# A change to a kernel

A Trainium2 kernel in raw Bass. Each change is traced through the code before it is run; then its result is given, and at the end why.

## The inputs

From the reference program:

~~~python
D_MODEL = 1024
BATCH = 1
SEQ = 512
DEPTH = 2
MLA_HEADS = 8
MLA_NOPE = 64
MLA_ROPE = 32
MLA_V = 64
Q_LORA = 256
KV_LORA = 256
DIFF_HEADS = 4
DIFF_D = 64
D_FF = 4 * D_MODEL
MLA_WIDTH = MLA_HEADS * MLA_V
DIFF_WIDTH = DIFF_HEADS * 2 * DIFF_D
D_MIX = MLA_WIDTH + DIFF_WIDTH
OFF_CQ = 0
OFF_CKV = OFF_CQ + Q_LORA
OFF_KR = OFF_CKV + KV_LORA
OFF_DQ = OFF_KR + MLA_ROPE
OFF_DK = OFF_DQ + DIFF_HEADS * 2 * DIFF_D
OFF_DV = OFF_DK + DIFF_HEADS * 2 * DIFF_D
P_IN = OFF_DV + DIFF_HEADS * 2 * DIFF_D
Q_BLOCK = 128
ROPE_THETA = 10000.0
EPS = 1e-6
SUBLN_EPS = 1e-5
kernel_name = "hybrid_mla_diffattn_alibi_encoder"
_drawn_inputs = setup_inputs
def setup_inputs(seed: int = 0) -> dict:
    key = jax.random.key(seed)
    ks = jax.random.split(key, 18)
    f32 = jnp.float32
    L = DEPTH
    def w(k, shape, fan_in):
        return jax.random.normal(k, shape, f32) * (fan_in ** -0.5)
    def gain(k, shape):
        return 1.0 + 0.01 * jax.random.normal(k, shape, f32)
    return {
        "x": jax.random.normal(ks[0], (BATCH, SEQ, D_MODEL), f32),
        "w_in": w(ks[1], (L, D_MODEL, P_IN), D_MODEL),
        "g_mix": gain(ks[2], (L, D_MODEL)),
        "g_q": gain(ks[3], (L, Q_LORA)),
        "g_kv": gain(ks[4], (L, KV_LORA)),
        "w_uq": w(ks[5], (L, Q_LORA, MLA_HEADS * (MLA_NOPE + MLA_ROPE)), Q_LORA),
        "w_ukv": w(ks[6], (L, KV_LORA, MLA_HEADS * (MLA_NOPE + MLA_V)), KV_LORA),
        "lam_q1": 0.1 * jax.random.normal(ks[7], (L, DIFF_D), f32),
        "lam_k1": 0.1 * jax.random.normal(ks[8], (L, DIFF_D), f32),
        "lam_q2": 0.1 * jax.random.normal(ks[9], (L, DIFF_D), f32),
        "lam_k2": 0.1 * jax.random.normal(ks[10], (L, DIFF_D), f32),
        "g_sub": gain(ks[11], (L, 2 * DIFF_D)),
        "w_out": w(ks[12], (L, D_MIX, D_MODEL), D_MIX),
        "g_mlp": gain(ks[13], (L, D_MODEL)),
        "w_up": w(ks[14], (L, D_MODEL, D_FF), D_MODEL),
        "w_down": w(ks[15], (L, D_FF, D_MODEL), D_FF),
        "g_final": gain(ks[16], (D_MODEL,)),
    }
def setup_inputs(seed=0):
    import zlib
    import numpy as np
    out = dict(_drawn_inputs(seed))
    spreads = {}
    factors = {'g_mix': 5.301,
     'g_q': 8.0,
     'g_kv': 8.0,
     'lam_q2': 4.606,
     'g_sub': 26.975,
     'g_mlp': 5.051,
     'g_final': 32.244}
    for name, (base, spread) in spreads.items():
        noise = np.random.default_rng([zlib.crc32(name.encode()), seed]).standard_normal(out[name].shape)
        drawn = base * np.exp(spread * noise) if base else spread * noise
        out[name] = __import__('jax').numpy.asarray(drawn.astype(out[name].dtype))
    for name, factor in factors.items():
        out[name] = (out[name] * factor).astype(out[name].dtype)
    return out
~~~

## The kernel

This version passes the check below. Parts that the changes do not touch are left out, as marked.

~~~python
import math
from contextlib import ExitStack
import concourse.bass as bass
from concourse import mybir
F32 = mybir.dt.float32
F32R = mybir.dt.float32r
ALU = mybir.AluOpType
ACT = mybir.ActivationFunctionType
AX_X = mybir.AxisListType.X
P = 128
SEQ, D_MODEL, DEPTH = 512, 1024, 2
KD = D_MODEL // P
TT = SEQ // P
MLA_HEADS, NOPE, ROPE, MLA_V = 8, 64, 32, 64
LORA = 256
KC = LORA // P
DIFF_HEADS, DIFF_D = 4, 64
D_FF = 4 * D_MODEL
QK = NOPE + ROPE
DIFF_W = DIFF_HEADS * 2 * DIFF_D
OFF_CQ, OFF_CKV, OFF_KR = 0, LORA, 2 * LORA
OFF_DQ = OFF_KR + ROPE
OFF_DK = OFF_DQ + DIFF_W
OFF_DV = OFF_DK + DIFF_W
P_IN = OFF_DV + DIFF_W
EPS, SUBLN_EPS = 1e-6, 1e-5
ROPE_THETA = 10000.0
FC = 4
CHUNKS = D_FF // (FC * P)
BLK = 1024
# ... lines 31 to 36 left out
G_MIX, G_MLP = 0, DEPTH * KD
# ... lines 38 to 40 left out
G_SUB = G_KV + DEPTH * KC
G_ROWS = G_SUB + DEPTH
# ... lines 43 to 46 left out
LATENT_USES = ["cq0", "cq1", "ckv0", "ckv1", "kr"]
HEAD_USES = [f"{d}{g}" for g in range(DIFF_HEADS) for d in ("dk", "dq")]
# ... lines 49 to 54 left out
        for use in (f"dk{g}", f"dq{g}"):
# ... lines 56 to 58 left out
    for use, n in (("q0", 9), ("kp0", 11), ("v0", 12), ("v1", 13), ("q1", 15), ("v2", 16), ("v3", 18)):
# ... lines 60 to 79 left out
HALVES = list(range(KD // 2, KD)) + list(range(KD // 2))
# ... lines 81 to 90 left out
USES = EARLY_USES + OUTM_USES + MLP_USES
USE = {u: k for k, u in enumerate(USES)}
BANK = {}
# ... lines 94 to 96 left out
        BANK[u] = banks[k % len(banks)]
NTH = {}
BANK_USES = [0] * 4
# ... lines 100 to 102 left out
MISC = ["mix_c", "mix_b", "q_c", "q_b", "kv_c", "kv_b"]
# ... lines 104 to 106 left out
MISC_AT = {m: k for k, m in enumerate(MISC)}
BLOCKS = [(u, 0) for u in LATENT_USES] + [("dv", b) for b in range(TT)] + [(u, 0) for u in HEAD_USES]
# ... lines 109 to 112 left out
BLOCK_AT = {b: k for k, b in enumerate(BLOCKS)}
NBLK = len(BLOCKS)
STAGES = 2
RING = 4
SLOTS = RING + 1
OUTD_AT, OUTM_AT = BLOCK_AT[("outd", 0)], BLOCK_AT[("outm", 2)]
SLOT = [b % RING if b < OUTD_AT else
# ... lines 120 to 122 left out
STAGE = [b % STAGES for b in range(NBLK)]
assert (NBLK - OUTM_AT) % RING == 0
assert SLOT[BLOCK_AT[("ukv", 0)]] == RING - 1
def previous(b, slots=SLOT):
    before = [a for a in range(b) if slots[a] == slots[b]]
    if before:
        return before[-1]
    return max(a for a in range(NBLK) if slots[a] == slots[b]) - NBLK
CHAIN = 3
def trunk(nc, x, w_in, g_mix, g_q, g_kv, w_uq, w_ukv, lam_q1, lam_k1, lam_q2, lam_k2,
# ... lines 133 to 141 left out
    u_hi = place("u_hi", [P, KD, SEQ], F32R)
# ... lines 143 to 157 left out
    xin = place("xin", [P, TT, D_MODEL], F32, region)
# ... lines 159 to 162 left out
    stage = place("stage", [P, STAGES, BLK], F32)
    w_at = at_byte[0]
    w_hi = place("w_hi", [P, SLOTS, BLK], F32R)
# ... lines 166 to 179 left out
    ident = place("ident", [P, P], F32)
# ... lines 181 to 185 left out
    g_rows = place("g_rows", [P, P], F32, region + 16 * kb)
    g_cols = place("g_cols", [P, G_ROWS], F32)
    gsl = place("gsl", [P, DEPTH], F32)
    lam_r = place("lam_r", [4, 2, DIFF_D], F32, region + 17 * kb)
    lam_s = place("lam_s", [4, 4], F32)
    lam_b = place("lam_b", [P, DEPTH], F32)
    nmx = place("nmx", [P, 6], F32)
    rsum = place("rsum", [P, 6], F32)
    coefs = place("coefs", [P, 6], F32)
    tabq = consts[:, C_TABQ:C_TABQ + SEQ]
    tabk = consts[:, C_TABK:C_TABK + SEQ]
    sign = consts[0:4, C_SIGN:C_SIGN + DEPTH]
# ... lines 198 to 203 stand in the diff
            sem = ctx.enter_context(nc.semaphore(name))
            per_layer[id(sem)] = per
            counters.append(sem)
            return sem
        def once(name):
            return ctx.enter_context(nc.semaphore(name))
        stage_full = [once(f"stage_full{s}") for s in range(STAGES)]
        w_hi_made, w_lo_made = counter("w_hi_made", NBLK), counter("w_lo_made", NBLK)
        proj_done = counter("proj_done", len(USES))
        bank_free = [counter(f"bank{b}_free", BANK_USES[b]) for b in range(4)]
        misc_done, misc_free = counter("misc_done", len(MISC)), counter("misc_free", len(MISC))
        u_hi_made, u_lo_made = counter("u_hi_made", 2 * KD), counter("u_lo_made", 2 * KD)
        sq_ready, ss_acc = counter("sq_ready", 2 * KD + 2 * KC), counter("ss_acc", 2 * KD + 2 * KC)
# ... lines 217 to 222 left out
        v_hi_made, k_hi_made = counter("v_hi_made", TT), counter("k_hi_made", MLA_HEADS)
        q_hi_made, q_lo_made = (counter(n, MLA_HEADS) for n in ("q_hi_made", "q_lo_made"))
        sc_done, sc_free = (counter(n, 2 * DSTEPS + MSTEPS) for n in ("sc_done", "sc_free"))
        mx_ready, e_ready = counter("mx_ready", MSTEPS), counter("e_ready", 2 * DSTEPS)
        coef_ready, t1_ready, w_ready = counter("coef_ready", STEPS), counter("t1_ready", DSTEPS), counter("w_ready", DSTEPS)
        p_ready = counter("p_ready", MSTEPS)
        tr_done, pt_hi_made, pt_lo_made = (counter(n, STEPS) for n in ("tr_done", "pt_hi_made", "pt_lo_made"))
        o_half = counter("o_half", MLA_HEADS)
        o_hi_made, o_lo_made = counter("o_hi_made", KD), counter("o_lo_made", KD)
        hid_f, hid_hi_made, hid_lo_made = (counter(n, CHUNKS * FC) for n in ("hid_f", "hid_hi_made", "hid_lo_made"))
        chain_done = counter("chain_done", CHAIN)
# ... lines 234 to 239 stand in the diff
            return (l + 1) * per_layer[id(sem)] + k
        def freed(use):
            return bank_free[BANK[use]]
        def read_out(l, use):
            return freed(use), val(freed(use), l, NTH[use] + 1)
        def taken(l, use):
            return freed(use), val(freed(use), l, NTH[use])
        def stream_ready(l, j):
            return read_out(l - 1, f"down{CHUNKS - 1}_{j}")
        def block_used(l, b):
            if b < 0:
                l, b = l - 1, b + NBLK
            name, i = BLOCKS[b]
            if name == "dv":
                return dv_done, val(dv_done, l, i + 1)
            use = name
            if name in ("uq", "ukv"):
                use = LAST_Q
            elif name in ("outd", "outm"):
                use = f"{name}{2 * i + 1}"
            elif name.startswith("up"):
                use = f"{name}_{i}"
            elif name.startswith("down"):
                use = f"{name}_{2 * i + 1}"
            return proj_done, val(proj_done, l, USE[use] + 1)
        def staged(l, b):
            s = STAGE[b]
            return stage_full[s], (l * STAGE.count(s) + STAGE[:b].count(s) + 1) * 16
# ... lines 268 to 281 left out
        def u_low(k):
            return u_lo[:, (k + KD // 2) % KD, :]
        def layers(eng):
            return range(DEPTH)
        def cols(tile, base, l, per=1):
            return tile[:, bass.ds(l * per + base, 1)]
        def block_parts(b):
# ... lines 289 to 294 left out
            if name == "uq":
                hi = lambda t, s: t[:, s, :].rearrange("p (h c) -> p h c", h=MLA_HEADS)
                st = lambda s: stage[:, s, 0:MLA_HEADS * QK].rearrange("p (h c) -> p h c", h=MLA_HEADS)
                half = ROPE // 2
                return hi, st, [(0, 0, QK), (QK, NOPE + half, half), (QK + half, NOPE, half)]
            if name == "ukv":
                hi = lambda t, s: t[:, s, :].rearrange("p (a h c) -> p h a c", a=2, h=MLA_HEADS)
                st = lambda s: stage[:, s, :].rearrange("p (h a c) -> p h a c", a=2, h=MLA_HEADS)
                return hi, st, [(0, 0, 2)]
            hi = lambda t, s: t[:, s:s + 1, :]
            st = lambda s: stage[:, s:s + 1, :]
            return hi, st, [(0, 0, BLK)]
# ... lines 307 to 353 stand in the diff
                sp.dma_start(out[0, tt * P:(tt + 1) * P, :], yout[:, tt, :]).then_inc(y_out, 16)
            sp.wait_ge(y_out, 16 * TT)
        @block.gpsimd
        def _(pool):
            nc.gpsimd.memset(ident[:, :], 0.0).then_inc(consts_made, 1)
            nc.gpsimd.memset(ones[:, :], 1.0).then_inc(consts_made, 1)
            nc.gpsimd.memset(mhalf[:, :], -0.5).then_inc(consts_made, 1)
            pool.wait_ge(consts_made, 3)
            nc.gpsimd.affine_select(out=ident[:, :], in_=ident[:, :], compare_op=ALU.not_equal, fill=1.0,
                                    base=0, pattern=[[-1, P]], channel_multiplier=1).then_inc(consts_made, 1)
# ... lines 364 to 369 stand in the diff
            def t1(l, i):
                pool.wait_ge(coef_ready, val(coef_ready, l, i + 1))
                t = 2 * (i % 3) + 1
                nc.gpsimd.tensor_scalar(e_slot(t), e_slot(t), coefs[:, t:t + 1], cols(lam_b, 0, l), ALU.mult, ALU.mult
                                        ).then_inc(t1_ready, 1)
            def normalise(l, i):
                pool.wait_ge(coef_ready, val(coef_ready, l, DSTEPS + i + 1))
                t = p_slot(i)
                nc.gpsimd.tensor_scalar(e_t[:, t, :], e_t[:, t, :], coefs[:, t:t + 1], 1.0, ALU.mult, ALU.mult
# ... lines 379 to 395 left out
        def _(act):
            for w, r0, n in ((g_mix, G_MIX, DEPTH * KD), (g_mlp, G_MLP, DEPTH * KD), (g_q, G_Q, DEPTH * KC),
                             (g_kv, G_KV, DEPTH * KC), (g_sub, G_SUB, DEPTH)):
                act.dma_start(g_rows[r0:r0 + n, :], w.rearrange("l (t p) -> (l t) p", p=P)).then_inc(g_in, 16)
            act.dma_start(g_rows[G_FINAL:G_FINAL + KD, :], g_final.rearrange("(t p) -> t p", p=P)).then_inc(g_in, 16)
            def split(l, b):
                s, r = SLOT[b], STAGE[b]
                act.wait_ge(*staged(l, b))
                act.wait_ge(*block_used(l, previous(b)))
                hi, st, parts = block_parts(b)
                for d, f, n in parts:
                    last = nc.scalar.activation(hi(w_hi, s)[:, :, d:d + n], st(r)[:, :, f:f + n], ACT.Copy)
                last.then_inc(w_hi_made, 1)
            def square(l, n, src):
                act.wait_ge(ss_acc, val(ss_acc, l, n - 1))
                nc.scalar.activation(tmp_s[:, n % 2, :], src, ACT.Square).then_inc(sq_ready, 1)
# ... lines 412 to 425 left out
            def hi_pt(l, n):
                act.wait_ge(tr_done, val(tr_done, l, n + 1))
                if n % TT == 0:
                    g = n // TT
                    act.wait_ge(misc_done, val(misc_done, l, MISC_AT[f"pv{g - 1}"] + 1 if g else 0))
                q = n % TT
                nc.scalar.activation(pt_hi[:, :, q * P:(q + 1) * P], TR_BANKS[n % 2].rearrange("p (k c) -> p k c", k=TT),
                                     ACT.Copy).then_inc(pt_hi_made, 1)
            def gen(l, use):
# ... lines 435 to 440 left out
                elif use[0] == "v":
                    tt = int(use[1:])
                    act.wait_ge(proj_done, val(proj_done, l, USE[use] + 1))
                    nc.scalar.activation(v_pack[:, tt, :, 0, :], bank[BANK[use]].rearrange("p (h c) -> p h c", h=MLA_HEADS),
                                         ACT.Copy).then_inc(v_hi_made, 1)
                elif use[0] == "k":
                    j = int(use[2:])
                    act.wait_ge(proj_done, val(proj_done, l, USE[use] + 1))
                    act.wait_ge(sc_done, val(sc_done, l, 2 * DSTEPS + TT * (2 * j - 2) if j else 2 * (DSTEPS - TT)))
                    if j == 1:
                        act.wait_ge(misc_done, val(misc_done, l, MISC_AT[f"pv{DIFF_HEADS - 1}"] + 1))
# ... lines 452 to 455 left out
                elif use[0] == "q":
# ... lines 457 to 459 left out
                    nc.scalar.activation(q_tile(hd)[0], tmp_y[:, 0, :], ACT.Copy).then_inc(q_hi_made, 1)
            def pv_out(l, g):
                act.wait_ge(misc_done, val(misc_done, l, MISC_AT[f"pv{g}"] + 1))
                if g < DIFF_HEADS:
                    act.wait_ge(o_lo_made, val(o_lo_made, l, g))
                    nc.scalar.activation(tmp_s[:, 0, :], MISC_BANK[:, :], ACT.Copy)
                    nc.scalar.activation(tmp_s[:, 1, :], MISC_BANK[:, :], ACT.Square).then_inc(misc_free, 1)
                else:
                    act.wait_ge(misc_free, val(misc_free, l, MISC_AT[f"pv{g}"]))
                    nc.scalar.activation(tmp_s[0:MLA_V, 1, :], MISC_BANK[MLA_V:P, :], ACT.Copy).then_inc(o_half, 1)
            def o_split(l, n, t):
                if n < DIFF_HEADS:
                    act.wait_ge(misc_free, val(misc_free, l, MISC_AT[f"sub{n}_b"] + 1))
# ... lines 473 to 484 stand in the diff
                    square(l, j, h[:, j, :])
                    nc.scalar.activation(gh[:, j, :], h[:, j, :], ACT.Copy, scale=g_cols[:, G_FINAL + j:G_FINAL + j + 1]
                                         ).then_inc(gh_made, 1)
                    return
                if j == 0:
                    act.wait_ge(proj_done, val(proj_done, l - 1, USE[f"up{CHUNKS - 1}_{FC - 1}"] + 1))
# ... lines 491 to 502 stand in the diff
                    split(l, k + RING)
                    if use == "kr":
                        act.wait_ge(proj_done, val(proj_done, l, USE[use] + 1))
                        nc.scalar.activation(krf[0:2 * ROPE, :], bank[BANK[use]][2 * ROPE:4 * ROPE, :], ACT.Copy
                                             ).then_inc(kr_half, 1)
                    elif use != "ckv1":
                        act.wait_ge(*read_out(l, use))
                        square(l, KD + k, e_t[:, k, :])
                for b in range(TT):
                    split(l, BLOCK_AT[("dv", b)] + RING)
                    if b == 0:
                        act.wait_ge(*read_out(l, "ckv1"))
                        square(l, KD + 3, e_t[:, 3, :])
                    if b in (2, 3):
                        for i in (0, 1) if b == 2 else (2, 3):
                            act.wait_ge(c_ready, val(c_ready, l, i + 1))
                            nc.scalar.activation(c_hi[:, i, :], e_t[:, i, :], ACT.Copy).then_inc(c_hi_made, 1)
# ... lines 520 to 525 left out
                for n in range(STEPS + 5):
# ... lines 527 to 539 left out
                    if n in (DSTEPS - 4, DSTEPS + 3):
                        for p in (0, 1) if n == DSTEPS - 4 else (2, 3):
                            act.wait_ge(kr_ready, val(kr_ready, l, 2))
                            act.wait_ge(sc_done, val(sc_done, l, 2 * (DSTEPS - TT)))
                            if p >= 2:
                                act.wait_ge(misc_done, val(misc_done, l, MISC_AT[f"pv{DIFF_HEADS - 1}"] + 1))
# ... lines 546 to 602 left out
        def _(dve):
# ... lines 604 to 608 left out
            def split(l, b):
                s, r = SLOT[b], STAGE[b]
                dve.wait_ge(w_hi_made, val(w_hi_made, l, b + 1))
                if BLOCKS[b][0] == "kr":
                    dve.wait_ge(*block_used(l, previous(b)))
                hi, st, parts = block_parts(b)
                for d, f, n in parts:
                    dst = (hi(w_hi, s)[:, :, 2 * ROPE + d:2 * ROPE + d + n] if BLOCKS[b][0] == "kr"
                           else hi(w_lo, s)[:, :, d:d + n])
                    last = nc.vector.tensor_tensor(dst, st(r)[:, :, f:f + n],
                                                   hi(w_hi, s)[:, :, d:d + n].bitcast(F32), ALU.subtract)
                last.then_inc(w_lo_made, 1)
            def add_square(l, n, first):
                dve.wait_ge(sq_ready, val(sq_ready, l, n + 1))
                if first:
                    nc.vector.tensor_copy(ss[:, :], tmp_s[:, n % 2, :]).then_inc(ss_acc, 1)
                else:
                    dve.wait_ge(ss_acc, val(ss_acc, l, n))
                    nc.vector.tensor_tensor(ss[:, :], ss[:, :], tmp_s[:, n % 2, :], ALU.add).then_inc(ss_acc, 1)
# ... lines 628 to 669 left out
            def gen(l, use):
# ... lines 671 to 681 left out
                elif use[0] == "o":
                    j = int(use[4:])
                    dve.wait_ge(sq_ready, val(sq_ready, l, j + 1))
                    nc.vector.tensor_tensor(h[:, j, :], h[:, j, :], b[:, :], ALU.add).then_inc(freed(use), 1)
                elif use[0] == "q":
                    dve.wait_ge(d_lo_made, val(d_lo_made, l, 2 * DIFF_HEADS))
                    dve.wait_ge(q_lo_made, val(q_lo_made, l, int(use[1:])))
                    nc.vector.tensor_tensor(tmp_y[:, 0, :], b[:, :], tabq, ALU.mult).then_inc(freed(use), 1)
            def gen_low(l, use):
                b = bank[BANK[use]]
                if use[0] == "d":
# ... lines 693 to 695 left out
                    nc.vector.tensor_tensor(lo, tmp_y[:, i % 2, :], hi.bitcast(F32), ALU.subtract).then_inc(d_lo_made, 1)
                    split(l, BLOCK_AT[(use, 0)] + RING)
                elif use[0] == "v":
                    tt = int(use[1:])
                    dve.wait_ge(v_hi_made, val(v_hi_made, l, tt + 1))
                    nc.vector.tensor_tensor(v_pack[:, tt, :, 1, :], b.rearrange("p (h c) -> p h c", h=MLA_HEADS),
                                            v_pack[:, tt, :, 0, :].bitcast(F32), ALU.subtract).then_inc(freed(use), 1)
                elif use[0] == "k":
                    j = int(use[2:])
                    for p in range(2):
                        dve.wait_ge(k_hi_made, val(k_hi_made, l, 2 * j + p + 1))
                        s = 2 * (j % 2) + p
                        last = nc.vector.tensor_tensor(k_pack[0:NOPE, s, 1, :], b[p * NOPE:(p + 1) * NOPE, :],
                                                       k_pack[0:NOPE, s, 0, :].bitcast(F32), ALU.subtract)
                    last.then_inc(freed(use), 1)
# ... lines 711 to 719 left out
            def pv_out(l, g):
                hd = g - DIFF_HEADS
                p = (hd % 2) * MLA_V
                dve.wait_ge(o_half, val(o_half, l, hd + 1))
                dve.wait_ge(o_lo_made, val(o_lo_made, l, DIFF_HEADS + hd // 2))
                nc.vector.tensor_tensor(tmp_s[p:p + MLA_V, 0, :], MISC_BANK[0:MLA_V, :], tmp_s[0:MLA_V, 1, :], ALU.add
                                        ).then_inc(misc_free, 1)
            def stream_low(l, k, j):
                dve.wait_ge(u_hi_made, val(u_hi_made, l, KD + k + 1))
# ... lines 729 to 745 stand in the diff
                    nc.vector.scalar_tensor_tensor(out=u_low(j), in0=h[:, j, :], scalar=cols(g_cols, G_MIX + j, l, KD),
# ... lines 747 to 759 stand in the diff
                    b = bank[BANK[use]]
                    dve.wait_ge(proj_done, val(proj_done, l, USE[use] + 1))
                    if use != "kr":
                        nc.vector.tensor_tensor(e_t[:, k, :], b[:, :], rb[:, :], ALU.mult).then_inc(freed(use), 1)
                        if use == "cq1":
                            add_square(l, KD, True)
                            add_square(l, KD + 1, False)
                    else:
                        if l == 0:
                            dve.wait_ge(c_in, 16)
                            dve.wait_ge(lam_e, 2)
                            nc.vector.tensor_scalar(lam_s[:, 2:2 + DEPTH], sign, lam_s[:, 1:2], None, ALU.mult
                                                    ).then_inc(lam_m, 1)
                        link(l, nc.vector.tensor_tensor(ck[0:2 * ROPE, :], tabk[0:2 * ROPE, :], rb[0:2 * ROPE, :], ALU.mult))
                        dve.wait_ge(kr_half, val(kr_half, l, 1))
                        nc.vector.tensor_tensor(krf[0:2 * ROPE, :], b[0:2 * ROPE, :], krf[0:2 * ROPE, :], ALU.add
                                                ).then_inc(freed(use), 1)
                        dve.wait_ge(*read_out(l, use))
                        link(l, nc.vector.tensor_tensor(krf[0:2 * ROPE, :], krf[0:2 * ROPE, :], ck[0:2 * ROPE, :], ALU.mult))
                        link(l, nc.vector.tensor_copy(ck[0:ROPE, :], krf[ROPE:2 * ROPE, :]))
                        nc.vector.tensor_tensor(krf[NOPE:QK, :], krf[0:ROPE, :], ck[0:ROPE, :], ALU.add
# ... lines 781 to 787 stand in the diff
                        stat_col(l, MISC_AT["q_c"], LORA, EPS)
                        add_square(l, KD + 2, True)
                        add_square(l, KD + 3, False)
                    if b == 1:
                        stat_row(l, MISC_AT["q_b"], rb_c[:, :])
                        for t in range(KC):
                            nc.vector.scalar_tensor_tensor(out=e_t[:, t, :], in0=e_t[:, t, :],
                                                           scalar=cols(g_cols, G_Q + t, l, KC), in1=rb_c[:, :],
                                                           op0=ALU.mult, op1=ALU.mult).then_inc(c_ready, 1)
# ... lines 797 to 803 left out
                for t in range(KC, 2 * KC):
                    nc.vector.scalar_tensor_tensor(out=e_t[:, t, :], in0=e_t[:, t, :],
                                                   scalar=cols(g_cols, G_KV + t - KC, l, KC), in1=rb_c[:, :],
                                                   op0=ALU.mult, op1=ALU.mult).then_inc(c_ready, 1)
# ... lines 808 to 811 left out
                for tt in range(TT):
                    dve.wait_ge(dv_hi_made, val(dv_hi_made, l, tt + 1))
# ... lines 814 to 933 left out
        def _(pe):
            def three(acc, terms, first, last):
                for t, ((a_hi, a_lo), (b_hi, b_lo)) in enumerate(terms):
                    for m, (a, b) in enumerate(((a_hi, b_hi), (a_hi, b_lo), (a_lo, b_hi))):
                        mm = nc.tensor.matmul(acc, a, b, start=first and t == 0 and m == 0,
                                              stop=last and t == len(terms) - 1 and m == 2)
                return mm
            def wtile(s, k, w=P):
                return w_hi[:, s, k * w:(k + 1) * w], w_lo[:, s, k * w:(k + 1) * w]
            def u(k):
                return u_hi[:, k, :], u_low(k)
            def stat_c(l, m, src=None):
                pe.wait_ge(misc_free, val(misc_free, l, m))
                for tt in range(TT):
                    mm = nc.tensor.matmul(MISC_BANK[:, tt:tt + 1], (ss[:, tt * P:(tt + 1) * P] if src is None
                                                                   else src[:, tt * P:(tt + 1) * P]),
                                          ones[:, 0:1], start=True, stop=True)
                mm.then_inc(misc_done, 1)
            def stat_b(l, m, k):
                pe.wait_ge(pow_done, val(pow_done, l, k + 1))
                pe.wait_ge(misc_free, val(misc_free, l, m))
                src = rs if k else rs_mix
                for tt in range(TT):
                    mm = nc.tensor.matmul(MISC_BANK[:, tt * P:(tt + 1) * P], src[:, tt:tt + 1].to_broadcast([P, P]), ident[:, :],
                                          start=True, stop=True)
                mm.then_inc(misc_done, 1)
            def score_pair(l, n):
# ... lines 961 to 966 left out
                for p, (a, b) in enumerate(((dq_hi, k_hi), (dq_hi, k_lo), (dq_lo, k_hi))):
                    for m in range(2):
                        rows = slice(m * DIFF_D, (m + 1) * DIFF_D)
                        mm = nc.tensor.matmul(SC_BANKS[(2 * n + m) % 3][:, :], a[rows, hd, q], b[rows, :],
# ... lines 971 to 985 left out
            def turn(l, n):
# ... lines 987 to 992 left out
                for kt in range(TT):
                    mm = nc.tensor.transpose(TR_BANKS[n % 2][:, kt * P:(kt + 1) * P], e_slot(t)[:, kt * P:(kt + 1) * P],
                                             ident[:, :])
                mm.then_inc(tr_done, 1)
            def values(l, g):
# ... lines 998 to 1009 left out
                for kt in range(TT):
                    for pt in (pt_hi, pt_lo):
                        mm = nc.tensor.matmul(MISC_BANK[:, :], v_pack[:, kt, hd, :, :].rearrange("p a c -> p (a c)"),
# ... lines 1013 to 1016 left out
            def head_sum(l, use, part):
                high, low = block_ready(l, BLOCK_AT[(use, 0)])
                pe.wait_ge(*high)
                pe.wait_ge(*low)
                pe.wait_ge(*taken(l, use))
                for t in part:
                    mm = three(bank[BANK[use]][:, :], [(wtile(SLOT[BLOCK_AT[(use, 0)]], t), u(t))], t == 0, t == KD - 1)
                if part[-1] == KD - 1:
                    mm.then_inc(proj_done, 1)
            def out_sum(l, use, part):
# ... lines 1027 to 1030 left out
                pe.wait_ge(*taken(l, use))
                s = SLOT[BLOCK_AT[(name, j // 2)]]
                for t in part:
# ... lines 1034 to 1036 left out
                    mm = three(bank[BANK[use]][:, :], [(w, o_tile(n))], t == 0, t == TT - 1)
                if part[-1] == TT - 1:
                    mm.then_inc(proj_done, 1)
            def latent_sum(l, use):
                pe.wait_ge(*taken(l, use))
# ... lines 1042 to 1044 left out
                for k in range(KC):
# ... lines 1046 to 1050 left out
                    if use[0] == "q":
                        terms.append((wtile(s, i), (c_hi[:, k, :], c_lo[:, k, :])))
                        continue
                    wv = [t[:, s, :] for t in (w_hi, w_lo)]
                    if use[0] == "k":
                        terms.append((tuple(w[:, i * P:(i + 1) * P] for w in wv), (c_hi[:, KC + k, :], c_lo[:, KC + k, :])))
                    else:
                        terms.append((tuple(c[:, KC + k, i * P:(i + 1) * P] for c in (c_hi, c_lo)),
# ... lines 1059 to 1089 stand in the diff
                for t in range(KD):
                    for m in range(2):
                        mm = nc.tensor.matmul(bank[BANK["kr"]][:, :], w_hi[:, SLOT[BLOCK_AT[("kr", 0)]], t * P:(t + 1) * P],
                                              u(t)[m], start=(t == 0 and m == 0), stop=(t == KD - 1 and m == 1))
                mm.then_inc(proj_done, 1)
                pe.wait_ge(pt_lo_made, val(pt_lo_made, l, 0))
                pe.wait_ge(*read_out(l, "ckv0"))
                pe.wait_ge(*read_out(l, "ckv1"))
                for b in range(TT):
                    pe.wait_ge(w_hi_made, val(w_hi_made, l, BLOCK_AT[("dv", b)] + 1))
                    pe.wait_ge(w_lo_made, val(w_lo_made, l, BLOCK_AT[("dv", b)] + 1))
                    s = SLOT[BLOCK_AT[("dv", b)]]
                    for tt in range(TT):
                        for k in range(2):
                            kk = 2 * b + k
                            mm = three(DV_BANKS[tt][:, :], [((u(kk)[0][:, tt * P:(tt + 1) * P],
                                                              u(kk)[1][:, tt * P:(tt + 1) * P]),
                                                             wtile(s, k, SEQ))], kk == 0, kk == KD - 1)
                    mm.then_inc(dv_done, 1)
                    if b == 0:
                        pe.wait_ge(ss_acc, val(ss_acc, l, KD + 2))
# ... lines 1111 to 1113 left out
                    if b == 2:
                        pe.wait_ge(ss_acc, val(ss_acc, l, KD + 4))
# ... lines 1116 to 1165 left out
                def up_sum(l, c, i, part):
# ... lines 1167 to 1171 left out
                    for k in part:
                        if c == 0:
                            pe.wait_ge(u_lo_made, val(u_lo_made, l, KD + k + 1))
                        mm = three(bank[BANK[use]][:, :], [(wtile(SLOT[BLOCK_AT[(f"up{c}", i)]], HALVES[k]), u(HALVES[k]))],
# ... lines 1176 to 1187 left out
                for kind, c in mlp_order()[1:]:
                    for i in range(FC):
# ... lines 1190 to 1196 left out
                        for j in range(2):
                            use = f"down{c}_{2 * i + j}"
                            pe.wait_ge(*taken(l, use))
                            for t in range(FC):
# ... lines 1201 to 1203 left out
                                mm = three(bank[BANK[use]][:, :], [(w, (hid_hi[:, c % 2, t, :], hid_lo[:, c % 2, t, :]))],
# ... lines 1205 to 1216 left out
            for tt in range(TT):
                for j in range(KD // 2):
                    mm = nc.tensor.transpose(Y_BANKS[1][tt][:, j * P:(j + 1) * P],
# ... lines 1220 to 1224 left out
def shape_constants(np):
# ... lines 1226 to 1231 left out
    scale = f(QK ** -0.5)
# ... lines 1233 to 1261 left out
~~~

## The check

Each version is built for the chip and then run in the instruction-level simulator with its race detector on. The run must end, and the outputs must be finite and agree with the reference within bounds. A version can fail by a data race, a semaphore race, a deadlock, NaN or inf, wrong values, a read of memory that it has not written, or a refusal by the build. The simulator fills memory that was never written with NaN and refuses most reads of bytes that still belong to an earlier tile.

## Change 1, to the kernel above

~~~diff
--- before.py
+++ after.py
@@ -198,6 +198,7 @@
     with ExitStack() as ctx:
         bank = [ctx.enter_context(nc.psum_tensor(f"bank{b}", [P, SEQ], F32)) for b in range(8)]
         MISC_BANK, SC_BANKS, TR_BANKS, DV_BANKS = bank[5], bank[2:5], bank[6:8], [bank[2], bank[3], bank[6], bank[7]]
+        X_BANKS = [bank[b] for b in (4, 5, 6, 7, 2, 3, 4, 5)]
         Y_BANKS = ([bank[b] for b in (4, 6, 7, 0)], [bank[b] for b in (1, 2, 3, 5)])
         per_layer, counters = {}, []
         def counter(name, per):
@@ -234,6 +235,7 @@
         x_in = [once(f"x_in{j}") for j in range(KD // 2)]
         c_in, g_in, lam_in, consts_made = once("c_in"), once("g_in"), once("lam_in"), once("consts_made")
         xt_done, gt_done, gt_copied = once("xt_done"), once("gt_done"), once("gt_copied")
+        h_left, h_right = once("h_left"), once("h_right")
         lam_e, lam_m, lam_done = once("lam_e"), once("lam_m"), once("lam_done")
         gh_made, yt_done, y_left, y_right, y_out = (once(n) for n in ("gh_made", "yt_done", "y_left", "y_right", "y_out"))
         def val(sem, l, k):
@@ -307,47 +309,51 @@
         block = ctx.enter_context(nc.Block())
         @block.sync
         def _(sp):
-            for sem in counters:
-                sp.sem_inc(sem, per_layer[id(sem)] - (2 if any(sem is f for f in bank_free[0:4]) else 0))
+            def load(l, b):
+                name, i = BLOCKS[b]
+                s = STAGE[b]
+                dst = stage[:, s, :]
+                if name == "dv":
+                    src = w_in[l].rearrange("(k p) m -> p k m", p=P)[:, 2 * i:2 * i + 2, OFF_DV:P_IN]
+                    dst = dst.rearrange("p (k m) -> p k m", k=2)
+                elif name == "uq":
+                    src = w_uq[l][i * P:(i + 1) * P, :]
+                    dst = stage[:, s, 0:MLA_HEADS * QK]
+                elif name == "ukv":
+                    src = w_ukv[l][i * P:(i + 1) * P, :]
+                elif name == "kr":
+                    src = w_in[l].rearrange("(k p) m -> p k m", p=P)[:, :, OFF_KR:OFF_DQ]
+                    dst = stage[:, s, 0:KD * ROPE].rearrange("p (k m) -> p k m", k=KD)
+                elif name in ("outd", "outm"):
+                    k0 = KD // 2 if name == "outd" else 0
+                    src = w_out[l].rearrange("(k p) m -> p k m", p=P)[:, k0:k0 + TT, i * 256:(i + 1) * 256]
+                    dst = dst.rearrange("p (k m) -> p k m", k=TT)
+                elif name.startswith("down"):
+                    c = int(name[4:])
+                    src = w_down[l].rearrange("(k p) m -> p k m", p=P)[:, c * FC:(c + 1) * FC, i * 256:(i + 1) * 256]
+                    dst = dst.rearrange("p (k m) -> p k m", k=FC)
+                else:
+                    if name.startswith("up"):
+                        w, c0 = w_up, (int(name[2:]) * FC + i) * P
+                    else:
+                        base = {"cq": OFF_CQ, "ckv": OFF_CKV, "dk": OFF_DK, "dq": OFF_DQ}[name[:-1]]
+                        w, c0 = w_in, base + int(name[-1]) * P
+                    src = w[l].rearrange("(k p) m -> p k m", p=P)[:, :, c0:c0 + P]
+                    dst = dst.rearrange("p (k m) -> p k m", k=KD)
+                sp.dma_start(dst, src).then_inc(stage_full[s], 16)
+            load(0, 0)
             for j in range(KD // 2):
                 sp.dma_start(xin[:, :, j * 2 * P:(j + 1) * 2 * P],
                              x[0].rearrange("(t p) d -> p t d", p=P)[:, :, j * 2 * P:(j + 1) * 2 * P]).then_inc(x_in[j], 16)
+            load(0, 1)
             for l in layers(sp):
-                for b, (name, i) in enumerate(BLOCKS):
-                    if l == 0 and b == 2:
+                for b in range(STAGES if l == 0 else 0, NBLK):
+                    if l == 0 and b == RING:
                         sp.dma_start(consts[:, :], cst).then_inc(c_in, 16)
-                    s, last = STAGE[b], previous(b, STAGE)
+                    last = previous(b, STAGE)
                     sp.wait_ge(w_hi_made, val(w_hi_made, l, last + 1))
                     sp.wait_ge(w_lo_made, val(w_lo_made, l, last + 1))
-                    dst = stage[:, s, :]
-                    if name == "dv":
-                        src = w_in[l].rearrange("(k p) m -> p k m", p=P)[:, 2 * i:2 * i + 2, OFF_DV:P_IN]
-                        dst = dst.rearrange("p (k m) -> p k m", k=2)
-                    elif name == "uq":
-                        src = w_uq[l][i * P:(i + 1) * P, :]
-                        dst = stage[:, s, 0:MLA_HEADS * QK]
-                    elif name == "ukv":
-                        src = w_ukv[l][i * P:(i + 1) * P, :]
-                    elif name == "kr":
-                        src = w_in[l].rearrange("(k p) m -> p k m", p=P)[:, :, OFF_KR:OFF_DQ]
-                        dst = stage[:, s, 0:KD * ROPE].rearrange("p (k m) -> p k m", k=KD)
-                    elif name in ("outd", "outm"):
-                        k0 = KD // 2 if name == "outd" else 0
-                        src = w_out[l].rearrange("(k p) m -> p k m", p=P)[:, k0:k0 + TT, i * 256:(i + 1) * 256]
-                        dst = dst.rearrange("p (k m) -> p k m", k=TT)
-                    elif name.startswith("down"):
-                        c = int(name[4:])
-                        src = w_down[l].rearrange("(k p) m -> p k m", p=P)[:, c * FC:(c + 1) * FC, i * 256:(i + 1) * 256]
-                        dst = dst.rearrange("p (k m) -> p k m", k=FC)
-                    else:
-                        if name.startswith("up"):
-                            w, c0 = w_up, (int(name[2:]) * FC + i) * P
-                        else:
-                            base = {"cq": OFF_CQ, "ckv": OFF_CKV, "dk": OFF_DK, "dq": OFF_DQ}[name[:-1]]
-                            w, c0 = w_in, base + int(name[-1]) * P
-                        src = w[l].rearrange("(k p) m -> p k m", p=P)[:, :, c0:c0 + P]
-                        dst = dst.rearrange("p (k m) -> p k m", k=KD)
-                    sp.dma_start(dst, src).then_inc(stage_full[s], 16)
+                    load(l, b)
             for tt in range(TT):
                 sp.wait_ge(y_left, tt + 1)
                 sp.wait_ge(y_right, tt + 1)
@@ -364,6 +370,10 @@
             for side, (a, b) in enumerate(((lam_q1, lam_q2), (lam_k1, lam_k2))):
                 pool.dma_start(lam_r[0:2, side, :], a).then_inc(lam_in, 16)
                 pool.dma_start(lam_r[2:4, side, :], b).then_inc(lam_in, 16)
+            pool.wait_ge(*staged(0, 1))
+            pool.wait_ge(*block_used(0, previous(1)))
+            pool.wait_ge(w_hi_made, val(w_hi_made, 0, 1))
+            nc.gpsimd.tensor_copy(w_hi[:, SLOT[1], :], stage[:, STAGE[1], :]).then_inc(w_hi_made, 1)
             def power(l, m, k, dst):
                 pool.wait_ge(misc_free, val(misc_free, l, m + 1))
                 nc.gpsimd.tensor_tensor(dst[:, :], rc[:, :], mhalf[:, :], ALU.pow).then_inc(pow_done, 1)
@@ -473,12 +483,6 @@
                 else:
                     act.wait_ge(misc_free, val(misc_free, l, MISC_AT[f"pv{2 * n - DIFF_HEADS + 1}"] + 1))
                 nc.scalar.activation(t[0], tmp_s[:, 0, :], ACT.Copy).then_inc(o_hi_made, 1)
-            for j in range(1, KD, 2):
-                act.wait_ge(xt_done, j + 1)
-                nc.scalar.activation(h[:, j, :], bank[j % 4][:, :], ACT.Copy).then_inc(bank_free[j % 4], 1)
-            for b in range(2):
-                split(0, b)
-            act.wait_ge(gt_copied, 1)
             def stream(l, j):
                 act.wait_ge(*stream_ready(l, j))
                 if l == DEPTH:
@@ -491,12 +495,37 @@
                 nc.scalar.activation(u_hi[:, j, :], h[:, j, :], ACT.Copy, scale=cols(g_cols, G_MIX + j, l, KD)
                                      ).then_inc(u_hi_made, 1)
                 square(l, j, h[:, j, :])
-            for j in range(KD):
-                stream(0, j)
+            def first_high(j):
+                act.wait_ge(xt_done, j + 1)
+                nc.scalar.activation(u_hi[:, j, :], X_BANKS[j][:, :], ACT.Copy, scale=cols(g_cols, G_MIX + j, 0, KD)
+                                     ).then_inc(u_hi_made, 1)
+            def first_copy(j):
+                nc.scalar.activation(h[:, j, :], X_BANKS[j][:, :], ACT.Copy).then_inc(h_left, 1)
+            split(0, 0)
+            act.wait_ge(gt_copied, 1)
+            for j in range(4):
+                first_high(j)
+            first_copy(0)
+            first_copy(1)
+            for j in range(4, KD):
+                first_high(j)
+            act.wait_ge(h_left, 2)
+            square(0, 0, h[:, 0, :])
+            square(0, 1, h[:, 1, :])
+            first_copy(4)
+            act.wait_ge(w_hi_made, val(w_hi_made, 0, 2))
+            split(0, 2)
+            first_copy(2)
+            first_copy(3)
+            act.wait_ge(h_left, 5)
+            for n, j in enumerate((4, 2, 3)):
+                square(0, n + 2, h[:, j, :])
+            split(0, 3)
+            for j in range(5, KD):
+                act.wait_ge(h_right, j - 4)
+                square(0, j, h[:, j, :])
             for l in layers(act):
                 if l == 0:
-                    for b in range(2, RING):
-                        split(0, b)
                     act.wait_ge(lam_e, 1)
                     nc.scalar.activation(lam_s[:, 1:2], lam_s[:, 0:1], ACT.Exp).then_inc(lam_e, 1)
                 for k, use in enumerate(LATENT_USES):
@@ -729,17 +758,6 @@
                 nc.vector.scalar_tensor_tensor(out=u_low(j), in0=h[:, j, :], scalar=cols(g_cols, G_MLP + j, l, KD),
                                                in1=u_hi[:, j, :].bitcast(F32), op0=ALU.mult, op1=ALU.subtract
                                                ).then_inc(u_lo_made, 1)
-            for j in range(0, KD, 2):
-                dve.wait_ge(xt_done, j + 1)
-                nc.vector.tensor_copy(h[:, j, :], bank[j % 4][:, :]).then_inc(bank_free[j % 4], 1)
-                if j == 0:
-                    dve.wait_ge(gt_done, 1)
-                    nc.vector.tensor_copy(g_cols[:, :], bank[6][:, 0:G_ROWS]).then_inc(gt_copied, 1)
-            dve.wait_ge(lam_in, 64)
-            nc.vector.tensor_tensor_reduce(lam_r[:, 0, :], lam_r[:, 0, :], lam_r[:, 1, :], 1.0, 0.0, ALU.mult, ALU.add,
-                                           lam_s[:, 0:1]).then_inc(lam_e, 1)
-            for b in range(2):
-                split(0, b)
             def stream(l, j):
                 if l < DEPTH:
                     dve.wait_ge(u_hi_made, val(u_hi_made, l, j + 1))
@@ -747,13 +765,38 @@
                                                    in1=u_hi[:, j, :].bitcast(F32), op0=ALU.mult, op1=ALU.subtract
                                                    ).then_inc(u_lo_made, 1)
                 add_square(l, j, j == 0)
+            def first_low(j):
+                dve.wait_ge(u_hi_made, val(u_hi_made, 0, j + 1))
+                nc.vector.scalar_tensor_tensor(out=u_low(j), in0=X_BANKS[j][:, :], scalar=cols(g_cols, G_MIX + j, 0, KD),
+                                               in1=u_hi[:, j, :].bitcast(F32), op0=ALU.mult, op1=ALU.subtract
+                                               ).then_inc(u_lo_made, 1)
+            def first_copy(j):
+                nc.vector.tensor_copy(h[:, j, :], X_BANKS[j][:, :]).then_inc(h_right, 1)
+            for sem in counters:
+                dve.sem_inc(sem, per_layer[id(sem)])
+            dve.wait_ge(gt_done, 1)
+            nc.vector.tensor_copy(g_cols[:, :], bank[1][:, 0:G_ROWS]).then_inc(gt_copied, 1)
+            split(0, 0)
+            dve.wait_ge(gt_copied, 1)
             for j in range(KD):
-                stream(0, j)
+                first_low(j)
+            split(0, 1)
+            first_copy(5)
+            add_square(0, 0, True)
+            add_square(0, 1, False)
+            split(0, 2)
+            first_copy(6)
+            first_copy(7)
+            for n in range(2, KD):
+                add_square(0, n, False)
+            split(0, 3)
+            dve.wait_ge(lam_in, 64)
+            nc.vector.tensor_tensor_reduce(lam_r[:, 0, :], lam_r[:, 0, :], lam_r[:, 1, :], 1.0, 0.0, ALU.mult, ALU.add,
+                                           lam_s[:, 0:1]).then_inc(lam_e, 1)
+            split(0, RING)
+            split(0, RING + 1)
             for l in layers(dve):
                 chain[0] = 0
-                if l == 0:
-                    for b in range(2, RING):
-                        split(0, b)
                 stat_col(l, MISC_AT["mix_c"], D_MODEL, EPS)
                 stat_row(l, MISC_AT["mix_b"], rb[:, :])
                 for k, use in enumerate(LATENT_USES):
@@ -781,7 +824,8 @@
                                                 ).then_inc(kr_ready, 1)
                         nc.vector.tensor_tensor(krf[QK:P, :], krf[0:ROPE, :], ck[0:ROPE, :], ALU.add
                                                 ).then_inc(kr_ready, 1)
-                    split(l, k + RING)
+                    if l or k >= 2:
+                        split(l, k + RING)
                 for b in range(TT):
                     split(l, BLOCK_AT[("dv", b)] + RING)
                     if b == 0:
@@ -1059,31 +1103,66 @@
                                       tuple(w[:, MLA_HEADS * NOPE:] for w in wv)))
                 three(acc, terms, True, True).then_inc(proj_done, 1)
             pe.wait_ge(consts_made, 4)
+            for i in range(16):
+                nc.tensor.transpose(bank[7][:, 0:P], ident[:, :], ident[:, :])
             pe.wait_ge(g_in, 96)
-            nc.tensor.transpose(bank[6][:, 0:G_ROWS], g_rows[0:G_ROWS, :], ident[0:G_ROWS, 0:G_ROWS]).then_inc(gt_done, 1)
-            for j in range(KD):
+            nc.tensor.transpose(bank[1][:, 0:G_ROWS], g_rows[0:G_ROWS, :], ident[0:G_ROWS, 0:G_ROWS]).then_inc(gt_done, 1)
+            def first_turn(j):
                 pe.wait_ge(x_in[j // 2], 16)
-                if j >= 4:
-                    pe.wait_ge(bank_free[j % 4], val(bank_free[j % 4], -1, -1 + BANK_USES[j % 4]))
+                if j >= 6:
+                    pe.wait_ge(u_lo_made, val(u_lo_made, 0, j - 5))
+                    pe.wait_ge(h_left, j - 5)
                 for tt in range(TT):
-                    mm = nc.tensor.transpose(bank[j % 4][:, tt * P:(tt + 1) * P], xin[:, tt, j * P:(j + 1) * P], ident[:, :])
+                    mm = nc.tensor.transpose(X_BANKS[j][:, tt * P:(tt + 1) * P], xin[:, tt, j * P:(j + 1) * P], ident[:, :])
                 mm.then_inc(xt_done, 1)
+            def first_sum(part):
+                for k in part:
+                    pe.wait_ge(u_hi_made, val(u_hi_made, 0, k + 1))
+                    for m, w in enumerate(wtile(SLOT[0], k)):
+                        nc.tensor.matmul(bank[BANK["cq0"]][:, :], w, u_hi[:, k, :], start=(k == 0 and m == 0), stop=False)
+            for j in range(4):
+                first_turn(j)
+            pe.wait_ge(w_hi_made, val(w_hi_made, 0, 1))
+            pe.wait_ge(w_lo_made, val(w_lo_made, 0, 1))
+            pe.wait_ge(*taken(0, "cq0"))
+            first_sum(range(0, 2))
+            first_turn(4)
+            first_turn(5)
+            first_sum(range(2, 4))
+            first_turn(6)
+            first_turn(7)
+            first_sum(range(4, KD))
+            for k in range(KD):
+                pe.wait_ge(u_lo_made, val(u_lo_made, 0, k + 1))
+                mm = nc.tensor.matmul(bank[BANK["cq0"]][:, :], wtile(SLOT[0], k)[0], u_low(k), start=False, stop=k == KD - 1)
+            mm.then_inc(proj_done, 1)
+            pe.wait_ge(gt_copied, 1)
+            head_sum(0, "cq1", range(KD))
+            pe.wait_ge(h_left, 5)
+            head_sum(0, "ckv0", range(KD))
+            pe.wait_ge(h_right, 3)
+            pe.wait_ge(ss_acc, val(ss_acc, 0, KD))
+            stat_c(0, MISC_AT["mix_c"])
+            head_sum(0, "ckv1", range(0, KD // 2))
+            stat_b(0, MISC_AT["mix_b"], 0)
+            head_sum(0, "ckv1", range(KD // 2, KD))
             for l in layers(pe):
-                for use in ("cq0", "cq1"):
-                    pe.wait_ge(w_hi_made, val(w_hi_made, l, BLOCK_AT[(use, 0)] + 1))
-                    pe.wait_ge(w_lo_made, val(w_lo_made, l, BLOCK_AT[(use, 0)] + 1))
-                    pe.wait_ge(*taken(l, use))
-                for t in range(KD):
-                    pe.wait_ge(u_lo_made, val(u_lo_made, l, t + 1))
+                if l:
                     for use in ("cq0", "cq1"):
-                        mm = three(bank[BANK[use]][:, :], [(wtile(SLOT[BLOCK_AT[(use, 0)]], t), u(t))], t == 0, t == KD - 1)
-                        if t == KD - 1:
-                            mm.then_inc(proj_done, 1)
-                pe.wait_ge(ss_acc, val(ss_acc, l, KD))
-                stat_c(l, MISC_AT["mix_c"])
-                head_sum(l, "ckv0", range(KD))
-                stat_b(l, MISC_AT["mix_b"], 0)
-                head_sum(l, "ckv1", range(KD))
+                        pe.wait_ge(w_hi_made, val(w_hi_made, l, BLOCK_AT[(use, 0)] + 1))
+                        pe.wait_ge(w_lo_made, val(w_lo_made, l, BLOCK_AT[(use, 0)] + 1))
+                        pe.wait_ge(*taken(l, use))
+                    for t in range(KD):
+                        pe.wait_ge(u_lo_made, val(u_lo_made, l, t + 1))
+                        for use in ("cq0", "cq1"):
+                            mm = three(bank[BANK[use]][:, :], [(wtile(SLOT[BLOCK_AT[(use, 0)]], t), u(t))], t == 0, t == KD - 1)
+                            if t == KD - 1:
+                                mm.then_inc(proj_done, 1)
+                    pe.wait_ge(ss_acc, val(ss_acc, l, KD))
+                    stat_c(l, MISC_AT["mix_c"])
+                    head_sum(l, "ckv0", range(KD))
+                    stat_b(l, MISC_AT["mix_b"], 0)
+                    head_sum(l, "ckv1", range(KD))
                 pe.wait_ge(w_hi_made, val(w_hi_made, l, BLOCK_AT[("kr", 0)] + 1))
                 pe.wait_ge(w_lo_made, val(w_lo_made, l, BLOCK_AT[("kr", 0)] + 1))
                 pe.wait_ge(*taken(l, "kr"))
~~~

### Trace

1. Hunks in order.
- 198: `X_BANKS` maps j=0..7 to PSUM banks 4,5,6,7,2,3,4,5.
- 234: new semaphores `h_left`, `h_right`.
- 307 (sync): the initial counter increments leave this queue. `load(l, b)` is factored out, stage loads 0 and 1 go unguarded, and the `consts` load moves to b == 4.
- 364 (gpsimd): a copy makes `w_hi` slot 1 from stage 1 and increments `w_hi_made`.
- 473/491 (scalar): `first_high`, `first_copy`, and reordered splits 0, 2, 3 and squares.
- 729/747 (vector): counter initialisation, `g_cols` from bank 1, `first_low`, splits 0..3, then the lambda reduce, then splits 4 and 5 before the layer loop.
- 781: the vector latent loop skips its split for l=0, k<2.
- 1059 (tensor): warm-up in bank 7, gains into bank 1, `first_turn`, `first_sum`, and layer 0's cq0, cq1, ckv0, ckv1 and statistics ahead of the loop.

2. Counter initialisation. `val(sem, l, k)` is `(l + 1) * per + k`. The old value was per, less 2 for `bank_free[0:4]`, and two x copies per bank made up the 2. Those copies no longer increment `bank_free`, and the vector queue now adds full per, so `taken(0, "cq0")` starts from the right base. Can another engine increment a counter before its base? Scalar's `split(0, 0)` waits on `proj_done`, and `counters` lists `w_hi_made`, `w_lo_made`, `proj_done` in that order, so `w_hi_made` has its base by then. `u_hi_made` is first incremented after `gt_copied`, which follows the whole loop. Bases are in place.

3. Stage loads. Block 0 goes to stage 0 and block 1 to stage 1, one 16 each. Block 2 has last = 0 and waits for `w_hi_made` and `w_lo_made` at base+1; block 3 waits for base+2. The removed waits for blocks 0 and 1 concerned layer -1 only. `staged(0, 1)` is 16 on `stage_full[1]`, matching the one load. `dve.wait_ge(c_in, 16)` still has its source.

4. `w_hi_made` now has two producers. Scalar's split 0 gives base+1. Gpsimd waits for that and gives base+2. Scalar does `act.wait_ge(w_hi_made, val(w_hi_made, 0, 2))` before split 2 (base+3), then split 3 (base+4). Each threshold has one meaning. The gpsimd copy touches SBUF only, which that engine can reach.

5. Transpose bank reuse. Turn 6 writes bank 4, used by j=0, whose readers are `first_high(0)`, `first_low(0)` and scalar `first_copy(0)`. PE waits `u_lo_made` at base+1 and `h_left` at 1; the low follows the high by `u_hi_made`. Turn 7 writes bank 5 and waits for base+2 and 2. Turns 4 and 5 use banks 2 and 3 for the first time. Bank 7's warm-up and turn 3 are both TensorE writes in order. The bank assignment of the projection uses is left out. The gate `gt_copied` before cq1, `h_left` 5 before ckv0 and `h_right` 3 before ckv1 fit banks 1, 2 and 3. `stat_c` writes bank 5 after copies 1 (`h_left`) and 7 (`h_right` 3).

6. Could scalar and vector read one of these banks together? For example, `first_copy(0)` and `first_low(0)` both read bank 4, and no semaphore orders them. The Trainium skill's PSUM page says read against read in one bank and quadrant also collides. In steady pace vector runs one tile behind the highs, so `first_copy(0)` falls near `first_low(3)`, bank 7. This is possible on some schedule, not certain, and both accesses are reads.

7. Progress of the prologue. PE turns 0..3 need `x_in[0]` and `x_in[1]`. `first_sum(range(0, 2))` needs split 0 high and low plus u_hi 1 and 2. Scalar does highs 0..3, copies 0 and 1, then waits for `xt_done` 5, which PE gives after that first sum. Vector does `split(0, 0)`, then lows 0..7, needing highs up to 8; PE's turns 6 and 7 need only lows 1 and 2 and copies 1 and 2. No cycle appears. cq0 ends with `proj_done` base+1.

8. Squares. Scalar's square n waits for `ss_acc` at n-1. Vector's `add_square(0, 0)` comes after split 1 and `first_copy(5)`. Scalar squares 0 and 1, copies 4, splits 2, copies 2 and 3, then squares 2 once `ss_acc` reaches 1. Vector's split 2 needs `w_hi_made` base+3, given by scalar before its square 2. Squares 5..7 wait for `h_right` 1..3, and vector copies 5, 6, 7 before `add_square(0, 2)`. Scalar then does split 3 before square 5, matching vector, which needs squares only from scalar until its own `split(0, 3)`. All move.

9. Lambda. Vector's reduce needs `lam_in` 64 and increments `lam_e`; scalar waits for `lam_e` 1 and applies Exp. `lam_r` lies at `region + 17 * kb` and is now read later. What else is placed in that region is left out, so its overlap cannot be decided.

10. Vector then issues `split(0, RING)` = block 4. It waits for `w_hi_made` base+5. Scalar, at k=0 of the latent loop, runs `split(l, k + RING)`: stage 0 loaded after splits 2 on both sides, and `block_used` for block 0 needs `proj_done` base+1, given in step 7. That yields base+5, and vector finishes split 4.

11. Vector next issues `split(0, RING + 1)` = block 5, whose first line is `dve.wait_ge(w_hi_made, val(w_hi_made, l, b + 1))`, base+6. Who gives the sixth increment? So far: scalar 0, gpsimd 1, scalar 2, 3, 4, totalling five. The sixth is scalar's split 5 at k=1. But after split 4, scalar at k=0 with use "cq0" takes the branch `elif use != "ckv1"` and executes `act.wait_ge(*read_out(l, use))`.

12. `read_out(0, "cq0")` is `bank_free[BANK["cq0"]]` at base + NTH + 1. Its increment is vector's `nc.vector.tensor_tensor(e_t[:, k, :], b[:, :], rb[:, :], ALU.mult).then_inc(freed(use), 1)`. That stands in vector's latent loop, after `split(0, RING + 1)` on the same in-order queue. Could something else fill it? The x copies now increment `h_left` and `h_right`, and `sem_inc` adds only the base, so no printed line does.

13. So scalar waits for vector's cq0 read-out, and vector waits for scalar's split 5. Before the change vector read cq0 out first and split block 4 afterwards, then cq1 and block 5, so each read-out preceded the wait. Hoisting block 4 is harmless; hoisting block 5 closes the cycle. No timing avoids it: both waits depend on instructions behind the other wait.

14. Remaining places. PE's preamble through ckv1 may also stall: `stat_b` needs `pow_done`, after vector's `stat_col`, which is behind split 5. It only joins the stall. The skipped splits for k<2 match the hoisted pair in number, so `w_lo_made` is counted once per block.

15. Weighing. The bank read overlap of step 6 is possible only; the hidden overlay of step 9 is undecided. The cycle of steps 11 to 13 is certain in layer 0 on every schedule. The forecast is that the run stops with vector at split 5 and scalar at the cq0 read-out.

Verdict before the run: it deadlocks (chance of passing: 3 in 100).

### Result

The version failed with a data race.

~~~text
PsumBankConflict: PSUM bank conflict (core 0): Activation READ(bank4) and the earlier DVE READ(bank4) both use PSUM bank 4, partitions 0-31, and nothing orders them: the earlier instruction is DVE instruction #3 and engine Activation is only synchronized with DVE instructions through #1.
Prior Instruction I-2769 : DVE TensorScalarPtr wait:S[u_hi_made]>=17 out=[dt.float32r@u_lo_51_set+2048:[[4096, 128], [1, 512]]] in=[dt.float32@bank4_set:[[512, 128], [1, 512]], dt.float32@g_cols_91_set:[[50, 128], [1, 1]], dt.float32@u_hi_50_set:[[4096, 128], [1, 512]]] op0=AluOpType.mult reverse0=False op1=AluOpType.subtract reverse1=False apply_transpose=False is_tensor_scalar_addr=False is_scalar_tensor_tensor=True is_tensor_tensor_scan=False negate_second_output=False  update:S[u_lo_made]++1
Current Instruction I-939 : ACT Activation out=[dt.float32@h_49_set:[[4096, 128], [1, 512]]] in=[dt.float32@bank4_set:[[512, 128], [1, 512]], 0, 1, 0] func=ActivationFunctionType.Copy  update:S[h_left]++1
  Fi
~~~

## Trying a fix

Step 6 found this: I-2769 is `first_low(0)` (`u_hi_made` 16 + 1), I-939 `first_copy(0)`, both on bank 4, and ACT knows DVE only through #1, `gt_copied`. Each scalar copy must wait for its low. Steps 10 to 13's deadlock also needs curing, by hoisting scalar's splits 4 and 5.

~~~diff
--- before.py
+++ after.py
@@ -501,4 +501,5 @@
                                      ).then_inc(u_hi_made, 1)
             def first_copy(j):
+                act.wait_ge(u_lo_made, val(u_lo_made, 0, j + 1))
                 nc.scalar.activation(h[:, j, :], X_BANKS[j][:, :], ACT.Copy).then_inc(h_left, 1)
             split(0, 0)
@@ -529,6 +530,9 @@
                     act.wait_ge(lam_e, 1)
                     nc.scalar.activation(lam_s[:, 1:2], lam_s[:, 0:1], ACT.Exp).then_inc(lam_e, 1)
+                    split(0, RING)
+                    split(0, RING + 1)
                 for k, use in enumerate(LATENT_USES):
-                    split(l, k + RING)
+                    if l or k >= 2:
+                        split(l, k + RING)
                     if use == "kr":
                         act.wait_ge(proj_done, val(proj_done, l, USE[use] + 1))
~~~

Every scalar `first_copy(j)` now follows `first_low(j)`, which needs only a high that scalar issued earlier, so the wait makes no cycle. Scalar's splits 4 and 5 need `proj_done` base+1 and base+2, which PE gives before the statistics, and vector's hoisted splits then find base+5 and base+6. Each block is still split once. The risks left are the hidden bank assignments, the overlays in the region of `xin`, and the rounding of the gpsimd copy. Chance of passing: 80 in 100.

The patched version passed the check.

The passing run bears out the order after each low; the deadlock hunks were never tested alone, and the patched version was not run on a chip. The patch cures both faults and keeps both hoisted vector splits. It gives up overlap between a tile's low and scalar copy. The forecast's "needs only a high that scalar issued earlier" is false: in vector's queue `split(0, 0)` and the earlier lows come first. Those need scalar's `split(0, 0)` and earlier highs, all issued before the copy, so the new wait still closes no cycle.

## Why change 1 failed

The rule that decides stands in the message and on the Trainium skill's PSUM page: two engines may not access one bank and quadrant at once, reads included. The checker needs an order, not an actual overlap. Before the change each x bank had one reader, and the lows read `h`. On a chip an overlap would raise `PSUM_COLLISION` and mostly return wrong data. Whether they overlap was not run.

The trace in hindsight. Step 6 found the exact pair and quoted the right rule, then called it "possible on some schedule, not certain". Its estimate that the copy "falls near `first_low(3)`" had no line behind it. A missing order is what the checker reports, so the step's own finding that "no semaphore orders them" already settled the matter. Step 15 then ranked a later stop above it, although `first_copy(0)` comes long before Vector's `split(0, RING + 1)`.

The cycle of steps 11 to 13 holds by the printed code. That hang was not run, since the race stopped the simulation. The patched version lacks it: Scalar issues `split(0, RING)` and `split(0, RING + 1)` under `if l == 0:`, ahead of its latent loop, and skips them there for `k < 2` in layer 0.

To carry over. When a change makes two engines read one PSUM bank directly, look for an order, by one wait or a chain of them, between every pair of their accesses that share a bank and quadrant, reads included; a pair with no order is already a failure for this checker and outranks any stop later in program order.
